# Hybrid decoder layer with recurrent unit, windowed attention, cross-attention and feed-forward

A Trainium2 kernel in raw Bass, and a series of changes to it. Each change is traced through the code, then its result is given.

The kernel keeps 1088 tokens feature-major in SBUF and runs a feed-forward layer, a mixer with a recurrent unit and windowed attention, cross-attention to a memory, and a second feed-forward layer. Operands of the projections and feed-forward products are split into high and low float32r parts: weights on the GpSimd engine into two slots, activations on the scalar and vector engines, token columns in three chunks `CH`. Plain projections walk 27 pairs of weight tiles, and `GROUPS` turns a pair number into a count of finished products on `w_mm`. Windowed attention and cross-attention run over eight blocks in two-slot software pipelines, and the windowed one projects memory keys and values alongside through `memory_tile`. All ordering between engines comes from hand-counted semaphores, and many buffers share fixed SBUF offsets.

## The inputs

The reference program's inputs, by name, type and shape:

~~~text
x_prompt: float32 [1, 1024, 1024]
x_sample: float32 [8, 8, 1024]
mem_prompt: float32 [1, 256, 1024]
cache_mem_k: float32 [1, 8, 256, 4, 256]
cache_mem_v: float32 [1, 8, 256, 4, 256]
cache_swa_k: float32 [1, 8, 128, 2, 64]
cache_swa_v: float32 [1, 8, 128, 2, 64]
state_conv: float32 [1, 8, 3, 512]
state_lru_h: float32 [1, 8, 512]
g_ffn1: float32 [1, 1024]
w1_gate: float32 [1, 1024, 2816]
w1_up: float32 [1, 1024, 2816]
w1_down: float32 [1, 2816, 1024]
g_mix: float32 [1, 1024]
w_in: float32 [1, 1024, 1792]
conv_w: float32 [1, 4, 512]
conv_b: float32 [1, 512]
w_a: float32 [1, 8, 64, 64]
b_a: float32 [1, 512]
w_i: float32 [1, 8, 64, 64]
b_i: float32 [1, 512]
lam: float32 [1, 512]
sink: float32 [1, 8]
g_lru_out: float32 [1, 512]
g_attn_out: float32 [1, 512]
w_out: float32 [1, 1024, 1024]
g_xattn: float32 [1, 1024]
g_mem: float32 [1, 1024]
w_cq: float32 [1, 1024, 1024]
w_ck: float32 [1, 1024, 1024]
w_cv: float32 [1, 1024, 1024]
w_co: float32 [1, 1024, 1024]
g_ffn2: float32 [1, 1024]
w2_gate: float32 [1, 1024, 2816]
w2_up: float32 [1, 1024, 2816]
w2_down: float32 [1, 2816, 1024]
g_final: float32 [1024]
~~~

## The kernel

This version passes the check below. Parts that the changes do not touch are left out, as marked.

~~~python
from contextlib import ExitStack
import numpy as np
import concourse.bass as bass
from concourse import mybir
F32 = mybir.dt.float32
F32R = mybir.dt.float32r
ALU = mybir.AluOpType
ACT = mybir.ActivationFunctionType
AX_X = mybir.AxisListType.X
P = 128
D = 1024
KT = D // P
SEQ = 1024
NS, LS = 8, 8
TS = NS * LS
T = TS + SEQ
FF = 2816
FT = FF // P
FI = FT // 2
LRU = 512
LT = LRU // P
HD = 64
NH = 8
WIN = 128
NB = SEQ // WIN
KVH = 2
GRP = NH // KVH
NM = 256
XH = 4
XD = D // XH
EPS = 1e-6
IN_T = (2 * LRU + NH * HD + 2 * KVH * HD) // P
NEG = -1.0e30
CH = [(0, 364), (364, 362), (726, 362)]
NC = len(CH)
M_U, M_G, M_Q, M_K, M_V = 0, 4, 8, 12, 13
DOWN_BANKS = (6, 7, 0, 3, 1, 4, 2, 5)
COLS = {}
_n = 0
for _name, _w in [("g_ffn1", KT), ("g_mix", KT), ("g_xattn", KT), ("g_ffn2", KT), ("g_mem", KT), ("g_final", KT),
                  ("g_lru_out", LT), ("g_attn_out", LT), ("conv_w", 4 * LT), ("conv_b", LT), ("b_a", LT),
                  ("b_i", LT), ("lam", LT), ("sink", NH), ("sink_s", 4), ("h0", LT * NS), ("hist", LT * NS * 3)]:
    COLS[_name] = (_n, _w)
    _n += _w
NCST = _n
SM_CP, SM_CS, SM_HP, SM_HS = 0, LT * 3, LT * 3 + LT * NS * 3, LT * 3 + LT * NS * 3 + LT
NSM = SM_HS + LT * NS
PAIR_IN, PAIR_KV, PAIR_OUT, PAIR_CQ, PAIR_CO, PAIRS = 0, 7, 15, 19, 23, 27
GROUPS = [(PAIR_IN, PAIR_KV, 0, NC), (PAIR_KV, PAIR_OUT, 7 * NC, 0), (PAIR_OUT, PAIRS, 7 * NC, NC)]
NORMS = ("ffn1", "mix", "lru", "mem", "attn", "xattn", "ffn2", "final")
_TILES = {"lru": LT, "mem": 1, "attn": LT}
SQ0 = {k: sum(_TILES.get(j, KT) for j in NORMS[:n]) for n, k in enumerate(NORMS)}
SUM0 = {k: sum(1 if j == "mem" else NC for j in NORMS[:n]) for n, k in enumerate(NORMS)}
SPLIT0 = {k: n * NC * KT for n, k in enumerate(("ffn1", "mix", "cat", "xattn", "co", "ffn2"))}
def groups_before(pair):
    return max(base + (min(pair, b) - a) * each for a, b, base, each in GROUPS if pair > a) if pair else 0
class Steps:
    def __init__(self, eng, sem, base=0):
        self.eng, self.sem, self.base, self.n = eng, sem, base, 0
    def mark(self, ins):
        self.n += 1
        ins.then_inc(self.sem, 1)
        return self.base + self.n
    def done(self, ins):
        self.eng.wait_ge(self.sem, self.mark(ins))
def build(nc, t_in, t_out):
    ctx = ExitStack()
    with ctx:
        def sem(name):
            return ctx.enter_context(nc.semaphore(name))
        START = 16512
        LIMIT = 229344
        def at(name, shape, off, dt=F32):
            size = 4 * int(np.prod(shape[1:]))
            assert off % 32 == 0 and off + size <= LIMIT, (name, off, size)
            return nc.alloc_sbuf_tensor_at(name, shape, dt, offset=off)
        ROW = 4 * T
        X0 = START
        A0 = X0 + KT * ROW
        RS0 = A0 + 2 * KT * ROW
        W0 = RS0 + ROW
        C0 = W0 + 6 * 4096
        P0 = C0 + 928 + 512 + 576
        x = at("x", [P, KT, T], X0)
        act_hi = at("act_hi", [P, KT, T], A0, F32R)
        act_lo = at("act_lo", [P, KT, T], A0 + KT * ROW, F32R)
        rstd = at("rstd", [P, T], RS0)
        w_raw = [at(f"w_raw{s}", [P, KT, P], W0 + s * 4096) for s in range(2)]
        w_hi2 = at("w_hi2", [P, 2, KT, P], W0 + 8192, F32R)
        w_lo2 = at("w_lo2", [P, 2, KT, P], W0 + 16384, F32R)
        w_hi = [w_hi2[:, s, :, :] for s in range(2)]
        w_lo = [w_lo2[:, s, :, :] for s in range(2)]
        assert NCST * 4 <= 928 and NSM * 4 <= 576
        cst = at("cst", [P, NCST], C0)
        ones = at("ones", [P, P], C0 + 928)
        small = at("small", [P, NSM], C0 + 1440)
        ACC0 = P0 + 68608
        lrup = at("lrup", [P, 8, LT], ACC0 + 2 * ROW)
        acc = at("acc", [P, T], ACC0)
        sq = at("sq", [P, T], ACC0 + ROW)
        ff_raw_up = at("ff_raw_up", [P, KT, P], P0)
        ff_raw_down = at("ff_raw_down", [P, KT, P], P0 + 4096)
        up_hi = [at(f"up_hi{s}", [P, KT, P], P0 + 8192 + s * 4096, F32R) for s in range(2)]
        up_lo = [at(f"up_lo{s}", [P, KT, P], P0 + 16384 + s * 4096, F32R) for s in range(2)]
        dn_hi = [at(f"dn_hi{s}", [P, KT, P], P0 + 24576 + s * 4096, F32R) for s in range(2)]
        dn_lo = [at(f"dn_lo{s}", [P, KT, P], P0 + 32768 + s * 4096, F32R) for s in range(2)]
        hid_hi = [at(f"hid_hi{s}", [P, T], P0 + 40960 + s * ROW, F32R) for s in range(2)]
        hid_lo = [at(f"hid_lo{s}", [P, T], P0 + 40960 + (2 + s) * ROW, F32R) for s in range(2)]
        gate_t = at("gate_t", [P, T], P0 + 40960 + 4 * ROW)
        hid_t = at("hid_t", [P, T], P0 + 40960 + 5 * ROW)
# ... lines 111 to 114 left out
        bd = at("bd", [P, LT, 2, P], P0 + M_V * ROW)
        mem_kT = at("mem_kT", [P, KT, NM], P0 + M_G * ROW)
        mem_v = at("mem_v", [P, 2, D], P0 + M_G * ROW + 8192)
        mem_raw = at("mem_raw", [P, KT, NM], P0 + M_G * ROW + 8192)
        cur = [A0]
        def here(name, shape, dt=F32):
            tns = at(name, shape, cur[0], dt)
            cur[0] += -(-4 * int(np.prod(shape[1:])) // 32) * 32
            assert cur[0] <= RS0, name
            return tns
        rope_cos = here("rope_cos", [P, T])
        rope_sin = here("rope_sin", [P, T])
        masks = here("masks", [P, 2, 2 * WIN])
        ident = here("ident", [P, P])
        rotm = here("rotm", [P, P])
        s_m = [here(f"s_m{s}", [P, NH, 2 * WIN]) for s in range(2)]
        p_T = here("p_T", [P, 2, NH, WIN])
        q_r = here("q_r", [P, GRP, WIN])
        k_r = [here(f"k_r{s}", [P, WIN]) for s in range(2)]
        v_b = here("v_b", [P, WIN])
        v_n = [here(f"v_n{s}", [P, KVH * HD]) for s in range(2)]
        rot_q = here("rot_q", [P, GRP, WIN])
        rot_k = here("rot_k", [P, WIN])
        st8 = here("st8", [P, 8, NH])
        memn_hi = here("memn_hi", [P, KT, NM], F32R)
        memn_lo = here("memn_lo", [P, KT, NM], F32R)
        SA0 = P0 + IN_T * ROW
        kc_T = at("kc_T", [P, NS, WIN], SA0)
        v_c = at("v_c", [P, NS, KVH * HD], SA0 + 4096)
        qs_r = at("qs_r", [P, NS, GRP, LS], SA0 + 8192)
        ks_r = at("ks_r", [P, TS], SA0 + 9216)
        mask_s = at("mask_s", [P, WIN + LS], SA0 + 9472)
        SM0 = A0 + 2 * ROW + 2048 + 1024
        ss_m = at("ss_m", [P, 4, WIN + LS], SM0)
        pcs_T = at("pcs_T", [P, 4, P], SM0 + 2208)
        pns_T = at("pns_T", [LS, 4, P], SM0 + 2208 + 2048)
        vs_n = at("vs_n", [LS, NS, KVH * HD], SM0 + 8192)
        xq = at("xq", [P, KT, T], P0 + 33792)
        cur[0] = A0
        x_id = here("x_id", [P, P])
        xq_b = here("xq_b", [P, KT, P])
        xs_m = [here(f"xs_m{s}", [P, XH, NM]) for s in range(2)]
        xp_T = here("xp_T", [P, 2, XH, P])
        xst = here("xst", [P, 2, 4, XH])
        qs_b = here("qs_b", [P, KT, 32])
        ys_m = [here(f"ys_m{s}", [P, NM]) for s in range(2)]
        yp_T = here("yp_T", [P, 2, P])
        yst = here("yst", [P, 8])
        ck_T = [here(f"ck_T{s}", [P, KT, NM]) for s in range(2)]
        cv_n = [here(f"cv_n{s}", [P, 2, D]) for s in range(2)]
        y = at("y", [P, KT, T], P0)
        ps = ctx.enter_context(nc.psum_tensor("ps", [P, 8, 512], F32))
        def c_(name, j=0, n=1):
            o, w = COLS[name]
            return cst[:, o + j:o + j + n]
        def cd(name, j):
            return cst[:, bass.ds(j + COLS[name][0], 1)]
        cst_in = sem("cst_in")
        bd_in = sem("bd_in")
        x_in = [sem(f"x_in{c}") for c in range(NC)]
        ones_set = sem("ones_set")
        dve_own = sem("dve_own")
        act_own = sem("act_own")
        act_hi_done, act_lo_done = sem("act_hi_done"), sem("act_lo_done")
        memn_hi_done, memn_lo_done = sem("memn_hi_done"), sem("memn_lo_done")
        sq_done, sq_used = sem("sq_done"), sem("sq_used")
        ssq_mm, ssq_ev = sem("ssq_mm"), sem("ssq_ev")
        rms_done, rstd_done = sem("rms_done"), sem("rstd_done")
        def ffn_sems(tag):
            names = ("gu_in", "dn_in", "gu_split", "dn_split", "pool_own", "pool_dn", "gate_mm", "up_mm",
                     "gate_ev", "up_ev", "silu", "hid_f", "hid_hi", "hid_lo", "dn_mm", "dn_ev")
            return {n: sem(f"{tag}_{n}") for n in names}
# ... lines 187 to 191 left out
        STAGES = ("in", "out", "cq", "co")
# ... lines 193 to 207 left out
        rope_tab = sem("rope_tab")
        rot_mm, rope_done = sem("rot_mm"), sem("rope_done")
        sc_mm, sc_taken, nmax_done, exp_done, p_done = (
            sem("sc_mm"), sem("sc_taken"), sem("nmax_done"), sem("exp_done"), sem("p_done"))
        pt_mm, pt_ev = sem("pt_mm"), sem("pt_ev")
        vt_mm, vt_ev = sem("vt_mm"), sem("vt_ev")
        pv_mm, o_ev = sem("pv_mm"), sem("o_ev")
        kv_ev = sem("kv_ev")
        rot_ev, v_st, mem_mm = sem("rot_ev"), sem("v_st"), sem("mem_mm")
        swa_own = sem("swa_own")
        mem_in = sem("mem_in")
# ... lines 219 to 230 left out
        def pair_src(s, p):
            return t_in["w_plain"][s, p, :, :, :]
        @block.sync
        def _(sp):
            def load_gu(f, w, t, first=False):
                if not first:
                    sp.wait_ge(f["gu_split"], t)
                sp.dma_start(w_raw[0][:, :, :], w[t, 0, :, :, :]).then_inc(f["gu_in"], 16)
                sp.dma_start(ff_raw_up[:, :, :], w[t, 1, :, :, :]).then_inc(f["gu_in"], 16)
            def load_down(f, w, j, first=False):
                if not first:
                    sp.wait_ge(f["dn_split"], j)
                sp.dma_start(w_raw[1][:, :, :], w[j * 2, 2, :, :, :]).then_inc(f["dn_in"], 16)
                sp.dma_start(ff_raw_down[:, :, :], w[j * 2 + 1, 2, :, :, :]).then_inc(f["dn_in"], 16)
# ... lines 245 to 254 left out
            def load_pairs(a, b):
                with sp.Fori(a, b) as p:
                    for s in range(2):
                        sp.wait_ge(w_split[s], p)
                        sp.dma_start(w_raw[s][:, :, :], pair_src(s, p)).then_inc(w_in[s], 16)
# ... lines 260 to 272 left out
            load_pairs(1, PAIR_KV + 1)
            sp.wait_ge(w_mm[1], groups_before(PAIR_KV))
            for dst, src in ((rotm, "rotm"), (rope_cos, "cos"), (rope_sin, "sin"), (ident, "ident")):
                sp.dma_start(dst[:, :], t_in[src]).then_inc(rope_tab, 16)
            sp.dma_start(masks[:, :, :], t_in["masks"]).then_inc(swa_tab, 16)
            sp.wait_ge(lru_y, LT)
# ... lines 279 to 286 left out
            def load_cache(b, s):
                sp.dma_start(ck_T[s][:, :, :], t_in["ck"][b, :, :, :]).then_inc(ckv_in[s], 16)
                sp.dma_start(cv_n[s][:, :, :], t_in["cv"][b, :, :, :]).then_inc(ckv_in[s], 16)
# ... lines 290 to 298 left out
            sp.wait_ge(act_lo_done, SPLIT0["co"] + NC * KT)
            sp.wait_ge(w_split[0], PAIRS)
            sp.wait_ge(w_split[1], PAIRS)
            load_gu(f, t_in["w_ffn2"], 0, first=True)
            load_ffn(f, t_in["w_ffn2"])
        @block.gpsimd
        def _(pool):
            def split(raw, hi, lo, steps, last=None):
                one = ones[:, :].unsqueeze(1).to_broadcast([P, KT, P])
                steps.done(pool.tensor_tensor(hi[:, :, :], raw[:, :, :], one, ALU.mult))
                ins = pool.tensor_tensor(lo[:, :, :], raw[:, :, :], hi[:, :, :].bitcast(F32), ALU.subtract)
                steps.done(ins) if last is None else ins.then_inc(last, 1)
            def split_gu(f, t, s):
                pool.wait_ge(f["gu_in"], (t + 1) * 32)
                steps = Steps(pool, f["pool_own"], t * 3)
                split(w_raw[0], w_hi[s], w_lo[s], steps)
                split(ff_raw_up, up_hi[s], up_lo[s], steps, f["gu_split"])
            def split_down(f, j):
                pool.wait_ge(f["dn_in"], (j + 1) * 32)
                steps = Steps(pool, f["pool_dn"], j * 3)
                split(w_raw[1], dn_hi[0], dn_lo[0], steps)
                split(ff_raw_down, dn_hi[1], dn_lo[1], steps, f["dn_split"])
# ... lines 321 to 335 left out
            def split_plain(s, p):
                pool.wait_ge(w_in[s], (p + 1) * 16)
                split(w_raw[s], w_hi[s], w_lo[s], Steps(pool, w_pool, p * 2 + s), w_split[s])
# ... lines 339 to 342 left out
            for s in range(2):
                pool.wait_ge(f["up_mm"], (FT - 1 + s) * NC)
                split_plain(s, 0)
            def split_pairs(first, last, pair0, base):
                with pool.Fori(first, last) as p:
                    for s in range(2):
                        pool.wait_ge(w_mm[s], p * NC + (base - pair0 * NC))
                        split_plain(s, p)
# ... lines 351 to 365 left out
            f = ffn["ffn2"]
            pool.wait_ge(w_mm[0], groups_before(PAIRS))
            pool.wait_ge(stored, 16 * 9)
            split_gu(f, 0, 0)
            pool.wait_ge(w_mm[1], groups_before(PAIRS))
            split_ffn(f)
        @block.tensor
        def _(pe):
            def three(out, pairs, first, last):
                ins = None
                for n, (wh, wl, ah, al) in enumerate(pairs):
# ... lines 377 to 381 left out
            def product(out, wh, wl, c, feed):
# ... lines 383 to 388 left out
                return ins
            def sum_squares(key, chunks, adds):
                pe.wait_ge(sq_used, SQ0[key] + adds)
                for c, (o, n) in enumerate(chunks):
                    if c >= 2:
                        pe.wait_ge(ssq_ev, SUM0[key] + c - 1)
                    pe.matmul(ps[:, 6 + c % 2, 0:n], ones[:, :], acc[:, o:o + n], start=True, stop=True)\
                      .then_inc(ssq_mm, 1)
            def gu(f, t, s, feed=None, taken=None, norm=None):
                pe.wait_ge(f["gu_split"], t + 1)
                for c, (o, n) in enumerate(CH):
                    if taken:
                        taken(c)
                    product(ps[:, c, 0:n], w_hi[s], w_lo[s], c, feed).then_inc(f["gate_mm"], 1)
                    product(ps[:, 3 + c, 0:n], up_hi[s], up_lo[s], c, None).then_inc(f["up_mm"], 1)
                    if norm and c == 0:
                        sum_squares(norm, CH, KT)
            def down(f, j, t_before):
                pe.wait_ge(f["dn_split"], j + 1)
                for n_ in range(KT * NC):
# ... lines 409 to 416 left out
                    three(ps[:, bank, 0:n], [(dn_hi[s][:, m, :], dn_lo[s][:, m, :], hid_hi[s][:, o:o + n],
                                              hid_lo[s][:, o:o + n]) for s in range(2)], True, True)\
                        .then_inc(f["dn_mm"], 1)
            def ffn_layer(f, key, before):
                def after_gu(t):
                    def taken(c):
                        pe.wait_ge(f["gate_ev"], t * NC + c + 1)
                        pe.wait_ge(f["up_ev"], t * NC + c + 1)
                    return taken
                def after_down(j):
                    def taken(c):
                        at_ = max(DOWN_BANKS.index(c), DOWN_BANKS.index(3 + c))
                        pe.wait_ge(f["dn_ev"], j * (NC * KT) + (NC * KT - 8) + at_ + 1 + 8)
                    return taken
# ... lines 431 to 446 left out
            def plain(stage, pair0, pairs, feed, norm=None):
                tile(stage, pair0, 0, 0, feed=feed, norm=norm)
                tile(stage, pair0, 1, NC)
                with pe.Fori(1, pairs) as i:
                    for s in range(2):
                        tile(stage, i + pair0, s, i * (2 * NC) + s * NC)
            pe.wait_ge(ones_set, 1)
            ffn_layer(ffn["ffn1"], "ffn1", lambda: None)
            def lru_gates(ct):
# ... lines 456 to 459 left out
                for j in range(2 * NC):
# ... lines 461 to 464 left out
                    pe.matmul(ps[:, 6 + n_ % 2, 0:n], bd[:, ct, j // NC, :], mix[:, M_U + ct, o:o + n],
                              start=True, stop=True).then_inc(lru_mm, 1)
            plain("in", PAIR_IN, 4, "mix", norm="mix")
            for m in range(8, IN_T):
                if m < 8 + LT:
# ... lines 470 to 473 left out
            pe.wait_ge(ssq_ev, SUM0["lru"] + NC)
            sum_squares("mem", [(0, NM)], 1)
            pe.wait_ge(ssq_ev, SUM0["mem"] + 1)
            pe.wait_ge(g_ev["in"], 6 + 3 * IN_T)
            pe.wait_ge(rope_tab, 64)
            def blk(b):
                return bass.ds(b * WIN + TS, WIN)
            def rotate(b):
                if not (isinstance(b, int) and b == 0):
                    pe.wait_ge(rot_ev, b)
                if not isinstance(b, int) or b > 1:
                    pe.wait_ge(o_ev, b - 1)
                    pe.wait_ge(vt_ev, b - 1)
                    pe.wait_ge(kv_ev, b * 2 - 3)
                pe.matmul(ps[:, 6, :], rotm[:, :], mix[:, M_Q:M_Q + GRP, blk(b)], start=True, stop=True)
                pe.matmul(ps[:, 7, 0:WIN], rotm[:, :], mix[:, M_K, blk(b)], start=True, stop=True)\
                  .then_inc(rot_mm, 1)
            def scores(b, s):
                pe.wait_ge(rope_done, b + 1)
                pe.wait_ge(sc_taken, b + 1)
                for h in range(NH):
                    kv, g = divmod(h, GRP)
                    r = slice(kv * HD, kv * HD + HD)
                    for half in range(2):
                        k = k_r[1 - s] if half == 0 else k_r[s]
                        ins = pe.matmul(ps[:, h // 2, (h % 2) * 256 + half * WIN:(h % 2) * 256 + half * WIN + WIN],
                                        q_r[r, g, :], k[r, :], start=True, stop=True)
                ins.then_inc(sc_mm, 1)
            def turn_v(b):
                pe.wait_ge(v_st, b + 1)
                pe.wait_ge(kv_ev, b * 2 + 1)
                pe.transpose(ps[:, 7, WIN:2 * WIN], v_b[:, :], ident[:, :]).then_inc(vt_mm, 1)
            def turn_p(b, s, kv):
                pe.wait_ge(pt_ev, b * 2 + kv + 1)
                for g in range(GRP):
                    for half in range(2):
                        ins = pe.transpose(ps[:, 4 + half, g * WIN:(g + 1) * WIN],
                                           s_m[s][:, kv * GRP + g, half * WIN:(half + 1) * WIN], ident[:, :])
                ins.then_inc(pt_mm, 1)
            def weigh(b, s, kv):
                pe.wait_ge(pt_ev, b * 2 + kv + 2)
                for half in range(2):
                    v = v_n[1 - s] if half == 0 else v_n[s]
                    ins = pe.matmul(ps[kv * HD:(kv + 1) * HD, 6, :], v[:, kv * HD:(kv + 1) * HD],
                                    p_T[:, half, kv * GRP:(kv + 1) * GRP, :], start=(half == 0), stop=(half == 1))
                return ins
            def memory_tile(b, s, j):
                for slot in ((j,) if s == 0 else (0, 1)):
                    pe.wait_ge(w_split[slot], b + (PAIR_KV + 1))
                pe.wait_ge(kv_ev, b * 2 + j + 1)
                out = ps[:, 7, 256:512]
                for k in range(KT):
                    if s == 0:
                        ins = three(out, [(w_hi[j][:, k, :], w_lo[j][:, k, :], memn_hi[:, k, :],
                                           memn_lo[:, k, :])], k == 0, k == KT - 1)
                    else:
                        r = slice(j * P, (j + 1) * P)
                        ins = three(out, [(memn_hi[:, k, r], memn_lo[:, k, r], w_hi2[:, :, k, :],
                                           w_lo2[:, :, k, :])], k == 0, k == KT - 1)
                ins.then_inc(mem_mm, 1)
            def block_step(b, s, more=True, rot=True):
                if more:
                    scores(b + 1, 1 - s)
                pe.wait_ge(p_done, b + 1)
                turn_p(b, s, 0)
                if rot:
                    rotate(b + 2)
                turn_p(b, s, 1)
                pe.wait_ge(vt_ev, b + 1)
                if rot:
                    pe.wait_ge(rot_ev, b + 3)
                else:
                    pe.wait_ge(o_ev, b + 1)
                memory_tile(b, s, 0)
                weigh(b, s, 0)
                memory_tile(b, s, 1)
                weigh(b, s, 1).then_inc(pv_mm, 1)
                if more:
                    turn_v(b + 1)
# ... lines 553 to 558 left out
            with pe.Fori(0, NB // 2 - 1) as i:
                block_step(i * 2, 0)
                block_step(i * 2 + 1, 1)
            block_step(NB - 2, 0, rot=False)
            block_step(NB - 1, 1, more=False, rot=False)
            pe.wait_ge(kvc_in, 48)
# ... lines 565 to 601 left out
            def x_scores(b, half, s):
                pe.wait_ge(xq_st, b + 1)
                pe.wait_ge(x_exp, b + 1)
                for h in range(XH):
                    for d in range(2):
                        pe.matmul(ps[:, h // 2, (h % 2) * NM:(h % 2 + 1) * NM], xq_b[:, 2 * h + d, :],
                                  mem_kT[:, 2 * h + d, :], start=(d == 0), stop=(d == 1))
                pe.wait_ge(ckv_in[s], half * 32 + 32)
                for h in range(XH):
                    for d in range(2):
                        ins = pe.matmul(ps[32 * h:32 * h + 32, 2, 0:NM], qs_b[:, 2 * h + d, :],
                                        ck_T[s][:, 2 * h + d, :], start=(d == 0), stop=(d == 1))
                ins.then_inc(x_sc_mm, 1)
            def x_turn(b, s):
# ... lines 616 to 622 left out
                for mt in range(2):
                    ins = pe.transpose(ps[:, 5, mt * P:(mt + 1) * P], ys_m[s][:, mt * P:(mt + 1) * P], x_id[:, :])
                ins.then_inc(x_pt_mm, 1)
            def x_weigh(b, s):
                pe.wait_ge(x_pt_ev, b + 2)
# ... lines 628 to 639 left out
            def x_step(b, half, s, more=True):
                if more:
                    x_scores(b + 1, half + s, 1 - s)
                x_turn(b, s)
                x_weigh(b, s)
            x_scores(0, 0, 0)
            with pe.Fori(0, NB // 2 - 1) as i:
                x_step(i * 2, i, 0)
                x_step(i * 2 + 1, i, 1)
            x_step(NB - 2, NB // 2 - 1, 0)
            x_step(NB - 1, NB // 2 - 1, 1, more=False)
            plain("co", PAIR_CO, 4, "co")
            ffn_layer(ffn["ffn2"], "ffn2", lambda: pe.wait_ge(g_ev["co"], 6 + NC * KT))
            sum_squares("final", CH, KT)
        @block.scalar
        def _(act):
            def squares(key, tiles, src, ready):
                for m in range(tiles):
                    square(key, m, src(m), ready)
            def square(key, m, src, ready):
                ready(m)
                if not (isinstance(m, int) and m == 0):
                    act.wait_ge(sq_used, m + SQ0[key])
                act.activation(sq[:, :], src, ACT.Square).then_inc(sq_done, 1)
            def rms(key, n, chunks=NC):
                act.wait_ge(ssq_ev, SUM0[key] + chunks)
                act.activation(rstd[:, 0:n], rstd[:, 0:n], ACT.Sqrt).then_inc(rms_done, 1)
            def hi_parts(key, src, gain=None, ready=None):
                for c, (o, n) in enumerate(CH):
                    if ready:
                        ready(c)
                    for k in range(KT):
                        act.activation(act_hi[:, k, o:o + n], src(k)[:, o:o + n], ACT.Copy,
                                       scale=c_(gain, k) if gain else 1.0).then_inc(act_hi_done, 1)
            def ffn_tile(f, t, s, down_done):
                for c, (o, n) in enumerate(CH):
                    act.wait_ge(f["gate_ev"], t * NC + c + 1)
                    act.activation(gate_t[:, o:o + n], gate_t[:, o:o + n], ACT.Silu).then_inc(f["silu"], 1)
                if down_done is not None:
                    act.wait_ge(f["dn_mm"], down_done)
                for c, (o, n) in enumerate(CH):
# ... lines 681 to 690 left out
            def x_tile(k):
                return x[:, k, :]
            act.wait_ge(cst_in, 16)
            hi_parts("ffn1", x_tile, "g_ffn1", ready=lambda c: act.wait_ge(x_in[c], 16))
            squares("ffn1", KT, x_tile, lambda m: None)
            act.wait_ge(lru_sp, 1)
# ... lines 697 to 728 left out
            rms("lru", T)
            act.wait_ge(mem_in, 16)
            act.activation(s_m[0][:, :, :], mem_raw[:, :, :], ACT.Square).then_inc(sq_done, 1)
            rms("mem", NM, 1)
            act.wait_ge(lru_normed, LT + KT)
            act.activation(memn_hi[:, :, :], mem_raw[:, :, :], ACT.Copy).then_inc(memn_hi_done, 1)
            def exps(b, s):
                act.wait_ge(nmax_done, b + 1)
                for h in range(NH):
                    act.activation(s_m[s][:, h, :], s_m[s][:, h, :], ACT.Exp, bias=st8[:, 1, h:h + 1],
                                   scale=HD ** -0.5, accum_out=st8[:, 4, h:h + 1])
                act.activation(st8[:, 3, :], st8[:, 2, :], ACT.Exp).then_inc(exp_done, 1)
            def take_v(b, s):
                act.wait_ge(vt_mm, b + 1)
                act.activation(v_n[s][:, :], ps[:, 7, WIN:2 * WIN], ACT.Copy).then_inc(vt_ev, 1)
            def block_step(b, s, more=True):
                for kv in range(KVH):
                    act.wait_ge(pt_mm, b * 2 + kv + 1)
                    act.activation(p_T[:, :, kv * GRP:(kv + 1) * GRP, :], ps[:, 4:6, :], ACT.Copy)\
                       .then_inc(pt_ev, 1)
                if more:
                    exps(b + 1, 1 - s)
                    take_v(b + 1, 1 - s)
            act.sem_inc(pt_ev, 1)
            exps(0, 0)
            take_v(0, 0)
            with act.Fori(0, NB // 2 - 1) as i:
                block_step(i * 2, 0)
                block_step(i * 2 + 1, 1)
            block_step(NB - 2, 0)
            act.wait_ge(rope_done, NB)
            act.wait_ge(vt_ev, NB)
            act.dma_start(t_out["k_prompt"], k_r[1][:, :]).then_inc(stored, 16)
            act.dma_start(t_out["v_prompt"], v_n[1][:, :]).then_inc(stored, 16)
            block_step(NB - 1, 1, more=False)
            act.wait_ge(s_rot_mm, 1 + NS)
            act.activation(vs_n[:, :, :], ps[0:LS, 4:6, :], ACT.Copy).then_inc(s_pt_ev, 1)
# ... lines 766 to 780 left out
            def cat_tile(k):
                return mix[:, M_U + k, :] if k < LT else mix[:, M_Q + k - LT, :]
# ... lines 783 to 785 left out
            rms("attn", T)
            act.wait_ge(lru_normed, 2 * LT + KT)
            hi_parts("cat", cat_tile)
            act.dma_start(t_out["mem_k"], mem_kT[:, :, :]).then_inc(stored, 16)
            act.dma_start(t_out["mem_v"], mem_v[:, :, :]).then_inc(stored, 16)
            def plain_squares(stage, key):
                def ready(m):
                    act.wait_ge(g_ev[stage], m * NC + (6 + NC))
                for m in range(2):
                    square(key, m, x[:, m, :], ready)
                with act.Fori(2, KT) as m:
                    square(key, m, x[:, m, :], ready)
            plain_squares("out", "xattn")
            act.wait_ge(w_mm[1], groups_before(PAIR_CQ))
            hi_parts("xattn", x_tile, "g_xattn")
            rms("xattn", T)
            def x_exps(b, s):
                act.wait_ge(x_nmax, b + 1)
                for h in range(XH):
                    act.activation(xs_m[s][:, h, :], ps[:, h // 2, (h % 2) * NM:(h % 2 + 1) * NM], ACT.Exp,
                                   bias=xst[:, s, 1, h:h + 1], scale=XD ** -0.5, accum_out=xst[:, s, 2, h:h + 1])
                act.activation(ys_m[s][:, :], ps[:, 2, 0:NM], ACT.Exp, bias=yst[:, s * 4 + 1:s * 4 + 2],
                               scale=XD ** -0.5, accum_out=yst[:, s * 4 + 2:s * 4 + 3]).then_inc(x_exp, 1)
            def x_step(b, s, more=True):
                if more:
                    x_exps(b + 1, 1 - s)
                act.wait_ge(x_pt_mm, b + 1)
                act.activation(xp_T[:, :, :, :], ps[:, 3:5, :], ACT.Copy)
                act.activation(yp_T[:, :, :], ps[:, 5, 0:2 * P], ACT.Copy).then_inc(x_pt_ev, 1)
            act.sem_inc(x_exp, 1)
            act.sem_inc(x_pt_ev, 1)
            x_exps(0, 0)
            with act.Fori(0, NB // 2 - 1) as i:
                x_step(i * 2, 0)
                x_step(i * 2 + 1, 1)
            x_step(NB - 2, 0)
            x_step(NB - 1, 1, more=False)
            act.wait_ge(x_pv_mm, NB)
            act.wait_ge(x_o_ev, 1 + NB)
            hi_parts("co", lambda k: xq[:, k, :])
            plain_squares("co", "ffn2")
            act.wait_ge(w_mm[1], groups_before(PAIRS))
            hi_parts("ffn2", x_tile, "g_ffn2")
            rms("ffn2", T)
# ... lines 830 to 837 left out
        def _(dve):
            own = Steps(dve, dve_own)
            def take_out(out, src):
                return dve.tensor_scalar(out, src, 1.0, None, ALU.mult)
            def add_square(key, m):
                dve.wait_ge(sq_done, m + (SQ0[key] + 1))
                if isinstance(m, int) and m == 0:
                    dve.tensor_copy(acc[:, :], sq[:, :]).then_inc(sq_used, 1)
                else:
                    dve.wait_ge(sq_used, m + SQ0[key])
                    dve.tensor_tensor(acc[:, :], acc[:, :], sq[:, :], ALU.add).then_inc(sq_used, 1)
            def inverse_rms(key, width, chunks=CH):
                for c, (o, n) in enumerate(chunks):
                    dve.wait_ge(ssq_mm, SUM0[key] + c + 1)
                    dve.tensor_scalar(rstd[:, o:o + n], ps[:, 6 + c % 2, 0:n], 1.0 / width, EPS, ALU.mult, ALU.add)\
                       .then_inc(ssq_ev, 1)
                end = chunks[-1][0] + chunks[-1][1]
                dve.wait_ge(rms_done, NORMS.index(key) + 1)
                dve.reciprocal(rstd[:, 0:end], rstd[:, 0:end]).then_inc(rstd_done, 1)
                dve.wait_ge(rstd_done, NORMS.index(key) + 1)
            def lo_parts(key, src, gain=None):
                for c, (o, n) in enumerate(CH):
                    for k in range(KT):
                        dve.wait_ge(act_hi_done, SPLIT0[key] + c * KT + k + 1)
                        hi = act_hi[:, k, o:o + n].bitcast(F32)
                        if gain:
# ... lines 864 to 870 left out
                def gate(c):
                    o, n = CH[c]
                    dve.wait_ge(f["gate_mm"], t * NC + c + 1)
                    dve.tensor_tensor(gate_t[:, o:o + n], ps[:, c, 0:n], rstd[:, o:o + n], ALU.mult)\
                       .then_inc(f["gate_ev"], 1)
# ... lines 876 to 890 left out
            def ffn_lo(f, t, s):
                for c, (o, n) in enumerate(CH):
                    dve.wait_ge(f["hid_hi"], t * NC + c + 1)
                    dve.tensor_tensor(hid_lo[s][:, o:o + n], hid_t[:, o:o + n],
                                      hid_hi[s][:, o:o + n].bitcast(F32), ALU.subtract).then_inc(f["hid_lo"], 1)
            def ffn_take(f, j, m):
                for c, (o, n) in enumerate(CH):
                    dve.wait_ge(f["dn_mm"], j * (NC * KT) + m * NC + c + 1)
                    dve.scalar_tensor_tensor(out=x[:, m, o:o + n], in0=ps[:, DOWN_BANKS[(m * NC + c) % 8], 0:n],
                                             scalar=0.5, in1=x[:, m, o:o + n], op0=ALU.mult, op1=ALU.add)\
                       .then_inc(f["dn_ev"], 1)
            def ffn_layer(f, key, after):
                inverse_rms(key, D)
                dve.sem_inc(f["dn_ev"], 8)
# ... lines 905 to 922 left out
            def x_tile(k):
                return x[:, k, :]
            def scaled_take(stage, s, p, dst):
                for c, (o, n) in enumerate(CH):
                    dve.wait_ge(w_mm[s], slot_groups(stage, p, c))
                    dve.tensor_tensor(dst[:, o:o + n], ps[:, 3 * s + c, 0:n], rstd[:, o:o + n], ALU.mult)\
                       .then_inc(g_ev[stage], 1)
            def slot_groups(stage, p, c):
                a, _, base, each = GROUPS[0] if stage == "in" else GROUPS[2]
                return p * each + (base - a * each + c + 1)
# ... lines 933 to 961 left out
            def take_in(a, b):
                with dve.Fori(a, b) as p:
                    for s in range(2):
                        scaled_take("in", s, p, mix[:, bass.ds(p * 2 + s, 1), :].squeeze(1))
# ... lines 966 to 1018 left out
            for m in range(8, IN_T):
                if m < 8 + LT:
                    lru_tile(m - 8)
                scaled_take("in", m % 2, m // 2, mix[:, m, :])
            def norm_tiles(first, gain, before):
                for ct in range(LT):
                    tile_ = mix[:, first + ct, :]
                    dve.scalar_tensor_tensor(out=tile_, in0=tile_, scalar=c_(gain, ct), in1=rstd[:, :], op0=ALU.mult,
                                             op1=ALU.mult).then_inc(lru_normed, 1)
                dve.wait_ge(lru_normed, before + LT)
# ... lines 1029 to 1036 left out
            for k in range(KT):
                dve.scalar_tensor_tensor(out=mem_raw[:, k, :], in0=mem_raw[:, k, :], scalar=c_("g_mem", k),
                                         in1=rstd[:, 0:NM], op0=ALU.mult, op1=ALU.mult).then_inc(lru_normed, 1)
            dve.wait_ge(memn_hi_done, 1)
            dve.tensor_tensor(memn_lo[:, :, :], mem_raw[:, :, :], memn_hi[:, :, :].bitcast(F32), ALU.subtract)\
# ... lines 1042 to 1049 left out
            def blk(b):
                return bass.ds(b * WIN + TS, WIN)
            def over(ap, n, w):
                return ap.unsqueeze(1).to_broadcast([P, n, w])
            def rope_read(b):
                sin = rope_sin[:, blk(b)]
                dve.wait_ge(rot_mm, b + 1)
                dve.tensor_tensor(rot_q[:, :, :], ps[:, 6, :].rearrange("p (g w) -> p g w", g=GRP),
                                  over(sin, GRP, WIN), ALU.mult)
                dve.tensor_tensor(rot_k[:, :], ps[:, 7, 0:WIN], sin, ALU.mult).then_inc(rot_ev, 1)
            def rope(b, s, steps):
# ... lines 1061 to 1064 left out
                dve.tensor_tensor(q_r[:, :, :], q_r[:, :, :], rot_q[:, :, :], ALU.add)
                dve.tensor_tensor(k_r[s][:, :], k_r[s][:, :], rot_k[:, :], ALU.add).then_inc(rope_done, 1)
            def add_mask(b, s, mask):
                dve.wait_ge(sc_mm, b + 1)
                dve.tensor_tensor(s_m[s][:, :, :], ps[:, 0:4, :].rearrange("p a (h w) -> p (a h) w", w=2 * WIN),
                                  over(mask, NH, 2 * WIN), ALU.add).then_inc(sc_taken, 1)
            def maxima(b, s, steps):
                dve.wait_ge(sc_taken, b + 2)
                steps.done(dve.tensor_reduce(st8[:, 0, :], s_m[s][:, :, :], AX_X, ALU.max))
                steps.done(dve.tensor_tensor(st8[:, 0, :], st8[:, 0, :], st8[:, 7, :], ALU.max))
                steps.done(dve.tensor_scalar(st8[:, 1, :], st8[:, 0, :], -(HD ** -0.5), None, ALU.mult))
                dve.tensor_tensor(st8[:, 2, :], st8[:, 1, :], c_("sink", 0, NH), ALU.add).then_inc(nmax_done, 1)
# ... lines 1077 to 1083 left out
            def stage_v(b):
                if not (isinstance(b, int) and b == 0):
                    dve.wait_ge(vt_mm, b)
                take_out(v_b[:, :], mix[:, M_V, blk(b)]).then_inc(v_st, 1)
            ROPE_STEPS, SWA_STEPS = 1, 5
            def block_step(b, s, more=True, rot=True):
                steps = Steps(dve, swa_own, b * (ROPE_STEPS + SWA_STEPS) + (2 * ROPE_STEPS + SWA_STEPS))
                if more:
                    add_mask(b + 1, 1 - s, masks[:, 1, :])
                if rot:
                    rope_read(b + 2)
                if more:
                    maxima(b + 1, 1 - s, steps)
                if rot:
                    rope(b + 2, s, steps)
                if more:
                    stage_v(b + 1)
                for j in range(2):
                    dve.wait_ge(mem_mm, b * 2 + j + 1)
                    if s == 0:
                        to, src = mem_kT[:, bass.ds(b + j, 1), :].squeeze(1), ps[:, 7, 256:512]
                    else:
                        to, src = mem_v[:, j, bass.ds(b * P - P, 2 * P)], ps[:, 7, 256:512]
                    take_out(to, src).then_inc(kv_ev, 1)
                if more:
                    probabilities(b + 1, 1 - s, steps)
                    assert steps.n == SWA_STEPS + (ROPE_STEPS if rot else 0)
                dve.wait_ge(pv_mm, b + 1)
                take_out(mix[:, M_Q:M_Q + GRP, blk(b)], ps[:, 6, :].rearrange("p (g w) -> p g w", g=GRP))\
                    .then_inc(o_ev, 1)
# ... lines 1114 to 1161 left out
            def cat_tile(k):
                return mix[:, M_U + k, :] if k < LT else mix[:, M_Q + k - LT, :]
            lo_parts("cat", cat_tile)
            def plain_residual(stage, pair0, key):
                def take(m, p, s):
                    to = x[:, m, :] if isinstance(m, int) else x[:, bass.ds(m, 1), :].squeeze(1)
# ... lines 1168 to 1187 left out
            def xcol(b):
                return bass.ds(b * P + TS, P)
            def x_stage(b):
                dve.tensor_copy(qs_b[:, :, :], xq[:, :, bass.ds(b * LS, 32)])
                dve.tensor_copy(xq_b[:, :, :], xq[:, :, xcol(b)]).then_inc(xq_st, 1)
# ... lines 1193 to 1208 left out
            X_STEPS = 4
            def x_take(b):
                dve.wait_ge(x_pv_mm, b + 1)
                take_out(xq[:, :, xcol(b)], ps[:, 6:8, :].rearrange("p a (k w) -> p (a k) w", w=P))
                dve.tensor_copy(xq[:, :, bass.ds(b * LS, LS)],
                                ps[:, 5, 256:256 + TS].rearrange("p (k w) -> p k w", w=LS)).then_inc(x_o_ev, 1)
# ... lines 1215 to 1242 left out
_OUTS = {
# ... lines 1244 to 1246 left out
def tables():
    half = HD // 2
    inv = (10000.0 ** (-np.arange(half) / half)).astype(np.float32)
    pos = np.concatenate([np.tile(1024 + np.arange(LS), NS), np.arange(SEQ)]).astype(np.float32)
    ang = np.tile(inv, P // half)[:, None] * pos[None, :]
# ... lines 1252 to 1265 left out
def kernel(**inputs):
# ... lines 1267 to 1269 left out
    def per_tile(v):
        return v.reshape(-1, P).T
    def lhs_tiles(w):
        k, m = w.shape
        return w.reshape(k // P, P, m // P, P).transpose(2, 1, 0, 3)
# ... lines 1275 to 1285 left out
    def ffn_weights(n):
        return np.stack([lhs_tiles(a[f"w{n}_gate"][0]), lhs_tiles(a[f"w{n}_up"][0]),
                         a[f"w{n}_down"][0].reshape(FT, P, KT, P)], axis=1)
    tokens = np.concatenate([a["x_sample"].reshape(TS, D), a["x_prompt"][0]])
    def feature_major(v):
        return v.T.reshape(-1, P, v.shape[0]).transpose(1, 0, 2)
# ... lines 1292 to 1298 left out
    sink_s = np.tile(np.repeat(sink.reshape(KVH, GRP).T, LS, axis=0), (4, 2))
    parts = {
# ... lines 1301 to 1305 left out
        "sink": np.tile(sink, (P, 1)),
# ... lines 1307 to 1324 left out
    t_in = {k: nc.dram_tensor(f"in_{k}", v.shape, F32, kind="ExternalInput").ap() for k, v in host.items()}
    t_out = {k: nc.dram_tensor(f"out_{k}", s, F32, kind="ExternalOutput").ap() for k, s in _OUTS.items()}
# ... lines 1327 to 1346 left out
~~~

## The check

Each version is built for the chip and then run in the instruction-level simulator with its race detector on. The run must end, and the outputs must be finite and agree with the reference within bounds. A version can fail by a data race (a PSUM bank conflict among them), a semaphore race, a deadlock, NaN or inf, wrong values, a read of memory that it has not written, or a refusal by the build. The simulator fills memory that was never written with NaN and refuses most reads of bytes that still belong to an earlier tile.

## Change 1, to the kernel above

~~~diff
--- before.py
+++ after.py
@@ -656,7 +656,7 @@
             def squares(key, tiles, src, ready):
                 for m in range(tiles):
                     square(key, m, src(m), ready)
-            def square(key, m, src, ready):
+            def square(key, m, src, ready, first=False):
                 ready(m)
                 if not (isinstance(m, int) and m == 0):
                     act.wait_ge(sq_used, m + SQ0[key])
@@ -744,6 +744,7 @@
             def block_step(b, s, more=True):
                 for kv in range(KVH):
                     act.wait_ge(pt_mm, b * 2 + kv + 1)
+                    act.wait_ge(pv_mm, b)
                     act.activation(p_T[:, :, kv * GRP:(kv + 1) * GRP, :], ps[:, 4:6, :], ACT.Copy)\
                        .then_inc(pt_ev, 1)
                 if more:
@@ -801,6 +802,8 @@
             rms("xattn", T)
             def x_exps(b, s):
                 act.wait_ge(x_nmax, b + 1)
+                if not isinstance(b, int) or b > 1:
+                    act.wait_ge(x_pt_mm, b - 1)
                 for h in range(XH):
                     act.activation(xs_m[s][:, h, :], ps[:, h // 2, (h % 2) * NM:(h % 2 + 1) * NM], ACT.Exp,
                                    bias=xst[:, s, 1, h:h + 1], scale=XD ** -0.5, accum_out=xst[:, s, 2, h:h + 1])
~~~

The change gives `square` an unused parameter `first` and adds two scalar-engine waits, on `pv_mm` before the `p_T` copies and on `x_pt_mm` in `x_exps`. Two things are to be checked: whether `pv_mm` can reach `b` without the copies that wait for it, and whether `x_pt_mm` can reach `b - 1` without the exponentials of `x_exps(b, s)`.

Each `block_step` on the tensor engine runs `weigh(b, s, 1).then_inc(pv_mm, 1)` once, so `pv_mm` reaches `b` with the `weigh` of block b − 1. That `weigh` waits for `pt_ev` at 2(b − 1) + 3 = 2b + 1: one from `act.sem_inc(pt_ev, 1)` and two copies for each of blocks 0 to b − 1. The copies of block b stand behind `act.wait_ge(pt_mm, b * 2 + kv + 1)`, and `turn_p(b, s, 0)`, which brings 2b + 1, is issued after that `weigh`. The Trainium skill's TensorE page has matmuls, transposes among them, complete in program order. The new wait therefore finds its count reached.

On the scalar engine `x_step(b, s)` calls `x_exps(b + 1, 1 - s)` and then waits `act.wait_ge(x_pt_mm, b + 1)`. So `x_exps(b, s)` runs after the step of block b − 2 has already waited for b − 1. `x_exps` of block 7 asks for 6, which the step of block 5 awaited; block 1 asks for 0, and `x_exps(0, 0)` skips the wait.

`square` does not read `first`.

Verdict: it passes the check.

Result: the version passed the check.

## Change 2, to the kernel above

~~~diff
--- before.py
+++ after.py
@@ -86,10 +86,10 @@
         act_lo = at("act_lo", [P, KT, T], A0 + KT * ROW, F32R)
         rstd = at("rstd", [P, T], RS0)
         w_raw = [at(f"w_raw{s}", [P, KT, P], W0 + s * 4096) for s in range(2)]
+        w_hi = [at(f"w_hi{s}", [P, KT, P], W0 + 8192 + s * 4096, F32R) for s in range(2)]
+        w_lo = [at(f"w_lo{s}", [P, KT, P], W0 + 16384 + s * 4096, F32R) for s in range(2)]
         w_hi2 = at("w_hi2", [P, 2, KT, P], W0 + 8192, F32R)
         w_lo2 = at("w_lo2", [P, 2, KT, P], W0 + 16384, F32R)
-        w_hi = [w_hi2[:, s, :, :] for s in range(2)]
-        w_lo = [w_lo2[:, s, :, :] for s in range(2)]
         assert NCST * 4 <= 928 and NSM * 4 <= 576
         cst = at("cst", [P, NCST], C0)
         ones = at("ones", [P, P], C0 + 928)
~~~

The change allocates `w_hi` and `w_lo` as separate tensors at fixed offsets instead of taking them as slices of `w_hi2` and `w_lo2`. Two things are to be checked: whether each `w_hi[s]` and `w_lo[s]` covers exactly the bytes of slot `s` in `w_hi2` and `w_lo2`, and whether `memory_tile`'s reads through `w_hi2` and `w_lo2` stay ordered with `split`'s writes.

One slot holds `KT * P` = 1024 elements, 4096 bytes per partition. Slot `s` of `w_hi2` starts at `W0 + 8192 + s * 4096` and slot `s` of `w_lo2` at `W0 + 16384 + s * 4096`, the offsets given to the new tensors; the last byte ends at `W0 + 24576`, which is `C0`. The bytes match exactly.

`split_plain` writes `w_hi[s]`, then `w_lo[s]`, whose instruction raises `w_split[s]`. For block 1 `memory_tile` has `s` = 1 and waits for both slots at 1 + 8 = 9, reached by the split of pair 8. The data is in place before the read, and the diff changes no wait, so the order holds.

Ownership does not. Block 0 reads `w_hi[j]`, the tensor that was written. Block 1 is the first to pass `w_hi2[:, :, k, :]`, whose bytes were last written as `w_hi0` and `w_hi1` and still belong to them, so the simulator refuses the read. `w_lo2` has the same fault in the same call, after `w_hi2` in the operand tuple. A chip sees only addresses and would not be harmed.

Verdict: it reads memory that it has not written, or goes out of bounds.

Result: the version read memory that it had not written, or went out of bounds.

~~~text
RuntimeError: Attempt to read data for sbuf tensor w_hi2_59 (id: 16) accessed memory that's potentially conflicting with
  - w_hi0_55 (line 76, 
~~~

## Change 3, to the kernel above

~~~diff
--- before.py
+++ after.py
@@ -46,7 +46,7 @@
 SM_CP, SM_CS, SM_HP, SM_HS = 0, LT * 3, LT * 3 + LT * NS * 3, LT * 3 + LT * NS * 3 + LT
 NSM = SM_HS + LT * NS
 PAIR_IN, PAIR_KV, PAIR_OUT, PAIR_CQ, PAIR_CO, PAIRS = 0, 7, 15, 19, 23, 27
-GROUPS = [(PAIR_IN, PAIR_KV, 0, NC), (PAIR_KV, PAIR_OUT, 7 * NC, 0), (PAIR_OUT, PAIRS, 7 * NC, NC)]
+GROUPS = [(PAIR_IN, PAIR_KV, 0, NC), (PAIR_KV, PAIR_OUT, 7 * NC, 1), (PAIR_OUT, PAIRS, 7 * NC + 8, NC)]
 NORMS = ("ffn1", "mix", "lru", "mem", "attn", "xattn", "ffn2", "final")
 _TILES = {"lru": LT, "mem": 1, "attn": LT}
 SQ0 = {k: sum(_TILES.get(j, KT) for j in NORMS[:n]) for n, k in enumerate(NORMS)}
~~~

In `GROUPS`, the entry from `PAIR_KV` to `PAIR_OUT` now counts one group per pair, and the next entry's base rises by 8. Two things are to be checked: whether `w_mm[0]` and `w_mm[1]` each receive one increment for every pair in that range, and whether the later counts from `groups_before` and `slot_groups` equal the increments made when the awaited products finish.

`memory_tile` takes the pairs from `PAIR_KV`, waiting for `w_split[slot]` at `b + (PAIR_KV + 1)`, and ends in `ins.then_inc(mem_mm, 1)`. Its products are counted on `mem_mm`, so `w_mm[0]` and `w_mm[1]` still hold 7 × 3 = 21 when pair 15 begins. `groups_before(PAIR_OUT)` now claims 21 + 8 = 29.

For stage "out", `slot_groups` reads `GROUPS[2]`: pair 15, chunk 0 gives 45 + (29 − 45 + 0 + 1) = 30. The three products of pair 15 in slot 0 bring `w_mm[0]` to 24. The vector engine waits there for 30, takes nothing, and `g_ev["out"]` stays at its six credits. Those credits stand for the six banks `3 * s + c`, filled by pair 15's two tiles. The tensor engine needs a take on `g_ev["out"]` before pair 16 can reuse a bank; the vector engine needs six more products on `w_mm[0]` before it takes. Neither moves.

The scalar engine's `groups_before(PAIR_CQ)`, 41 against 33 reachable, is a second fault. It stands behind `plain_squares("out", "xattn")`, whose first wait on `g_ev["out"]` for 9 is already unmet.

Verdict: it deadlocks.

Result: the version deadlocked.

~~~text
DeadlockException: Deadlock detected!
simulate(): machine quiescent with 48 timeline(s) still parked — deadlock:
  core 0 I-3553: parked on DeviceAcquire { device: Engine { engine: PE, component: WAIT_STAGE }, role: OTHER, parts: DeviceParts { mask: 65535, mode: 0 } }
  core 0 I-3553: parked on SemWait { wait: SyncWait { sync_type: semaphore, id: 158, ant_name: Some("out_ev"), wait_mode: sem_ge_reg, wait_value: None, wait_reg: Some("PE_tmp_3550") }, receive_overhead_ns: 29 }
  core 0 I-3554: parked on DeviceAcquire { device: Engine { engine: PE, component: WAIT_STAGE }, role: OTHER, parts: DeviceParts { mask: 65535, mode: 0 } }
  core 0 I-3555: parked on DeviceAcquire { device: Engine { engine: PE, component: WAIT_STAGE }, role: OTHER, parts: DeviceParts { mask: 65535, mode: 0 } }
[cut]
~~~
